# A change to a kernel

A Trainium2 kernel in raw Bass. Each change is traced through the code before it is run; then its result is given, and at the end why.

## The inputs

From the reference program:

~~~python
D_MODEL = 2048
BATCH = 1
SEQ = 256
DEPTH = 1
NSA_HEADS = 16
NSA_KV_GROUPS = 4
NSA_HEAD_DIM = 128
CMP_BLOCK = 32
CMP_STRIDE = 16
SEL_BLOCK = 64
SEL_TOPK = 16
WINDOW = 512
Q_BLOCK = 128
ROPE_THETA = 10000.0
FORCED_SCORE = 1.0e4
SSM_EXPAND = 2
SSM_D_INNER = SSM_EXPAND * D_MODEL
SSM_HEAD_DIM = 64
SSM_HEADS = SSM_D_INNER // SSM_HEAD_DIM
SSM_GROUPS = 8
SSM_STATE = 128
CONV_WIDTH = 4
SSD_CHUNK = 128
XBC_W = SSM_D_INNER + 2 * SSM_GROUPS * SSM_STATE
D_FF = 4 * D_MODEL
EPS = 1e-6
NEG_INF = -1e30
TINY = 1e-30
Q_W = NSA_HEADS * NSA_HEAD_DIM
KV_W = NSA_KV_GROUPS * NSA_HEAD_DIM
NSA_GATE_W = 3 * NSA_HEADS
IN_SIZES = (Q_W, KV_W, KV_W, KV_W, KV_W, KV_W, KV_W, NSA_GATE_W,
            SSM_D_INNER, XBC_W, SSM_HEADS, 2 * D_MODEL)
IN_W = sum(IN_SIZES)
kernel_name = "nsa_mamba2_gated_hybrid_block"
~~~

The reference program's inputs, by name, type and shape:

~~~text
x: float32 [1, 256, 2048]
positions: int32 [1, 256]
norm_mix_w: float32 [1, 2048]
w_in: float32 [1, 2048, 19568]
cmp_pos_k: float32 [1, 32, 128]
cmp_pos_v: float32 [1, 32, 128]
cmp_k_w1: float32 [1, 4096, 128]
cmp_k_w2: float32 [1, 128, 128]
cmp_v_w1: float32 [1, 4096, 128]
cmp_v_w2: float32 [1, 128, 128]
conv_w: float32 [1, 4, 6144]
conv_b: float32 [1, 6144]
dt_bias: float32 [1, 64]
a_log: float32 [1, 64]
ssm_d: float32 [1, 64]
ssm_norm_w: float32 [1, 4096]
w_proj_nsa: float32 [1, 2048, 2048]
w_proj_ssm: float32 [1, 4096, 2048]
w_out: float32 [1, 2048, 2048]
norm_mlp_w: float32 [1, 2048]
w_up: float32 [1, 2048, 8192]
w_down: float32 [1, 8192, 2048]
norm_final_w: float32 [2048]
~~~

## The kernel

This version passes the check below. Parts that the changes do not touch are left out, as marked.

~~~python
from contextlib import ExitStack
import numpy as np
import concourse.bass as bass
from concourse import mybir
F32 = mybir.dt.float32
F32R = mybir.dt.float32r
BF16 = mybir.dt.bfloat16
I32 = mybir.dt.int32
ALU = mybir.AluOpType
ACT = mybir.ActivationFunctionType
AX = mybir.AxisListType
ds = bass.ds
P = 128
S = 256
D = 2048
# ... lines 16 to 29 left out
NC = 512
KT = 16
RING = 4
# ... lines 33 to 41 left out
C_KC, C_VC, C_KS, C_VS, C_KW, C_VW, C_AT = 0, 1, 2, 3, 4, 5, 6
C_PA = C_AT + 16
C_X0 = C_PA + 4
C_L1 = C_X0 + 2
C_PB1 = C_L1 + 8
C_L2 = C_PB1 + 4
C_PB2 = C_L2 + 6
C_WO = C_PB2 + 4
C_MLP = C_WO + 4
C_END = C_MLP + 32
UP, QUAD, TWO = 32, 20, 16
PHASE = UP + 2 * QUAD
G_MLP = 8 * C_MLP
G_END = G_MLP + 3 * PHASE + UP + QUAD + TWO
QUAD_ORDER = ([("n", c, j) for c in range(2) for j in (2, 3, 4, 5)] + [(c, 0, 0) for c in "abpq"] +
              [("n", 0, j) for j in (6, 7)] + [(c, 0, 1) for c in "abpq"] + [("n", 1, j) for j in (6, 7)])
TWO_ORDER = [("n", c, j) for c in range(2) for j in range(8)]
def tiles_of_phase(last):
    tiles, loads = [("n", x // 8, x % 8, x) for x in range(UP)], UP
    for q in range(2):
        for kind, c, j in (TWO_ORDER if last and q else QUAD_ORDER):
# ... lines 63 to 68 stand in the diff
EQ, EPV, EBC = 0, 1, 5
PER_AT = 5
E_X0 = E_AT + 4 * PER_AT + 1
E_L1 = E_X0 + 1
E_L2 = E_L1 + 4
E_PB2 = E_L2 + 3
E_WO = E_PB2 + 4
E_MLP = E_WO + 4
SL_S = ((13, 20, 26, 31),) * 3 + ((13, 17, 21, 25),)
A_MAX, A_EXP, A_SUM, A_MUL, A_TURN, A_PV = 1, 2, 4, 5, 6, 11
SL_Q, SL_BC = 11, (20, 20, 20, 38)
N_SMALL = 16
XA_X0 = C_PA
XA_UP = XA_X0 + 16
SS_WO = 2 + 2 * SG + 8
def build(nc, a, out):
    ctx = ExitStack()
    with ctx:
        def sb(name, shape, dt=F32, c=ctx):
            return c.enter_context(nc.sbuf_tensor(name, shape, dt))
        def sem(name):
            return ctx.enter_context(nc.semaphore(name))
        acc = [[ctx.enter_context(nc.psum_tensor(f"acc{i}{t}", [P, NC], F32)) for t in range(2)] for i in range(2)]
        TR = [ctx.enter_context(nc.psum_tensor(f"tr{b}", [P, NC], F32)) for b in range(2)]
        X6 = ctx.enter_context(nc.psum_tensor("x6", [P, NC], F32))
        X7 = ctx.enter_context(nc.psum_tensor("x7", [P, NC], F32))
        raw = sb("raw", [P, RING, 2, NC])
        hi = sb("hi", [P, RING, 2, NC], F32R)
        lo = sb("lo", [P, RING, 2, NC], F32R)
        LAh = sb("LAh", [P, KT, S], F32R)
        LAl = sb("LAl", [P, KT, S], F32R)
        LBh = sb("LBh", [P, KT, S], F32R)
        LBl = sb("LBl", [P, KT, S], F32R)
        GA = sb("GA", [P, 2, D])
        GB = sb("GB", [P, 2, D])
        BCT = sb("BCT", [P, KT, S])
        H = BCT[:, :, :].rearrange("p a b -> p (a b)").rearrange("p (t n) -> p t n", t=2)
# ... lines 106 to 125 left out
        s_raw = [sem(f"raw{i}") for i in range(RING)]
        s_hi = sem("hi_done")
        s_lo = sem("lo_done")
# ... lines 129 to 215 left out
        s_zg = sem("z_gated")
        s_yn = sem("normed_y_ready")
        s_e3 = sem("y_transposed")
        s_e3a = sem("y_read_by_act")
        s_e3d = sem("y_read_by_dve")
        s_hr = sem("residual_landed")
        s_tb = sem("blocks_turned")
        s_sp = [sem(f"turned_blocks_spread{n}") for n in range(2)]
        s_hw = sem("residual_weighted")
        s_l0 = sem("last_rows_multiplied")
        s_la = sem("last_rows_added")
        s_fr = sem("final_rsqrt_ready")
        s_rt = sem("final_root_ready")
        s_fin = [[sem(f"output_ready{t}{n}") for n in range(2)] for t in range(2)]
        s_wf = sem("final_weights_landed")
        s_out = sem("output_stored")
        s_wt = sem("weight_sums_made")
        s_sf = sem("row_sums_made")
        s_sfh = sem("row_sums_high_parts")
        s_sfl = sem("row_sums_low_parts")
# ... lines 236 to 241 stand in the diff
            sl = j % RING
            if not (isinstance(C, int) and 8 * C + j < RING):
                sp.wait_ge(s_lo, 8 * C + j - RING + 1)
            sp.dma_start(raw[:, sl, :, :], w[:, ds(k0 + 2 * j, 2), ds(c0, NC)]).then_inc(s_raw[sl], 16)
        def load_chunk(sp, C, w, k0, c0):
            for j in range(8):
                load_group(sp, C, j, w, k0, c0)
        def split_hi(act, C, j):
            sl = j % RING
            act.wait_ge(s_raw[sl], 16 * (2 * C + j // RING + 1))
            if not (isinstance(C, int) and 8 * C + j < RING):
                act.wait_ge(s_mm, 8 * C + j - RING + 1)
            act.activation(hi[:, sl, :, :], raw[:, sl, :, :], ACT.Copy).then_inc(s_hi, 1)
        def split_lo(dve, C, j):
            sl = j % RING
            dve.wait_ge(s_hi, 8 * C + j + 1)
            dve.tensor_tensor(lo[:, sl, :, :], raw[:, sl, :, :], hi[:, sl, :, :].bitcast(F32),
                              ALU.subtract).then_inc(s_lo, 1)
        def slots(eng, split, C, n, hooks, last=False):
            for s in range(n):
# ... lines 262 to 275 left out
        def mm_group(pe, g, par, j, Lh, Ll, n=NC):
            sl = g % RING if isinstance(g, int) else j % RING
            if not (isinstance(g, int) and g == 0):
                pe.wait_ge(s_lo, g + 1)
            for kk in range(2):
                k = 2 * j + kk
                if isinstance(g, int) and g == 0 and kk == 1:
                    pe.wait_ge(s_lo, 1)
                for t in range(2):
                    o = acc[par][t][:, 0:n]
                    xh, xl = Lh[:, k, t * P:(t + 1) * P], Ll[:, k, t * P:(t + 1) * P]
                    wh, wl = hi[:, sl, kk, 0:n], lo[:, sl, kk, 0:n]
                    pe.matmul(o, xh, wh, start=(k == 0), stop=False)
                    pe.matmul(o, xh, wl, start=False, stop=False)
                    x = pe.matmul(o, xl, wh, start=False, stop=(k == KT - 1))
            x.then_inc(s_mm, 1)
        def mm_rows(pe, g, par, j, t, Lh, Ll):
            sl = g % RING
            pe.wait_ge(s_lo, g + 1)
            for kk in range(2):
                k = 2 * j + kk
                o, xh, xl = acc[par][t][:, :], Lh[:, k, t * P:(t + 1) * P], Ll[:, k, t * P:(t + 1) * P]
                pe.matmul(o, xh, hi[:, sl, kk, :], start=False, stop=False)
                pe.matmul(o, xh, lo[:, sl, kk, :], start=False, stop=False)
                x = pe.matmul(o, xl, hi[:, sl, kk, :], start=False, stop=(k == KT - 1))
# ... lines 301 to 307 left out
        def pe_turn(pe, e, src, ready=(), banks=None, sm=None):
# ... lines 309 to 313 left out
            for b in range(2):
                for ct in (2 * b, 2 * b + 1):
                    for t in range(2):
                        x = pe.transpose((banks or TR)[b][:, (ct % 2) * S + t * P:(ct % 2) * S + (t + 1) * P],
                                         src[:, t, ct * P:(ct + 1) * P], identf[:, :])
                x.then_inc(sm or s_tr, 1)
        def act_split_t(act, e, Lh, k0, wc=None, banks=None, sm=None, done=None, halves=(0, 1)):
            for b in halves:
                act.wait_ge(sm or s_tr, 2 * e + b + 1)
                for c in range(2):
                    ct = 2 * b + c
                    o = Lh[:, k0 + ct, :] if isinstance(k0, int) else Lh[:, ds(k0 + ct, 1), :]
                    src = (banks or TR)[b][:, c * S:(c + 1) * S]
                    if not isinstance(k0, int):
                        src = src.unsqueeze(1)
                    x = act.activation(o, src, ACT.Copy, scale=wc[:, ct:ct + 1] if wc is not None else 1.0)
                x.then_inc(done or s_tra, 1)
        def dve_split_t(dve, e, Lh, Ll, k0, wc=None, banks=None, sa=None, done=None, halves=(0, 1)):
            for b in halves:
                dve.wait_ge(sa or s_tra, 2 * e + b + 1)
                for c in range(2):
                    ct = 2 * b + c
                    dyn = not isinstance(k0, int)
                    o = Ll[:, ds(k0 + ct, 1), :] if dyn else Ll[:, k0 + ct, :]
                    h = Lh[:, ds(k0 + ct, 1), :] if dyn else Lh[:, k0 + ct, :]
                    src = (banks or TR)[b][:, c * S:(c + 1) * S]
                    if dyn:
                        src = src.unsqueeze(1)
                    if wc is None:
                        x = dve.tensor_tensor(o, src, h.bitcast(F32), ALU.subtract)
                    else:
                        x = dve.scalar_tensor_tensor(o, src, wc[:, ct:ct + 1], h.bitcast(F32), ALU.mult, ALU.subtract)
            x.then_inc(done or s_trd, 1)
        def turn_blocks(dve, n, src):
            for t in range(2):
                x = dve.transpose(TBS[n % 2].rearrange("p (b c t j) -> p t c b j", b=4, c=4, t=2)[:, t, :, :, :],
                                  src[:, t, :].rearrange("p (c i b) -> p c b i", c=4, b=4))
            x.then_inc(s_tb, 1)
        def spread_blocks(eng, n, read):
            eng.wait_ge(s_tb, n + 1)
            eng.wait_ge(s_trd, read)
            for a in range(4):
                eng.dma_start(TSS[n % 2][:, S * a:S * (a + 1)], TBS[n % 2][32 * a:32 * (a + 1), :].rearrange("i (b n) -> i b n", b=4)).then_inc(s_sp[n % 2], 16)
# ... lines 357 to 359 left out
        def tokens(L, k0, n=4):
            return L[:, k0:k0 + n, :].rearrange("p c (t a j) -> p (c t) a j", t=2, a=4)
        def act_split_s(act, n, Lh, k0, wc=None, later=0):
            act.wait_ge(s_sp[n % 2], 64 * (n // 2 + 1) + later)
            if wc is None:
                x = act.activation(tokens(Lh, k0), spread(n), ACT.Copy)
            else:
                for ct in range(4):
                    x = act.activation(tokens(Lh, k0 + ct, 1), spread(n, ct), ACT.Copy, scale=wc[:, ct:ct + 1])
            x.then_inc(s_tra, 2)
        def dve_split_s(dve, n, e, Lh, Ll, k0, wc=None):
            dve.wait_ge(s_tra, 2 * e + 2)
            if wc is None:
                x = dve.tensor_tensor(tokens(Ll, k0), spread(n), tokens(Lh, k0).bitcast(F32), ALU.subtract)
            else:
                for ct in range(4):
                    for t in range(2):
                        x = dve.scalar_tensor_tensor(tokens(Ll, k0 + ct, 1)[:, t, :, :], spread(n, ct)[:, t, :, :], wc[:, ct:ct + 1],
                                                     tokens(Lh, k0 + ct, 1)[:, t, :, :].bitcast(F32), ALU.mult, ALU.subtract)
# ... lines 379 to 386 left out
        def view(size, pattern=None, **kw):
            v = early[:, used[0]:used[0] + size]
            used[0] += size
            assert used[0] <= KT * S
# ... lines 391 to 406 left out
        def V_(t, b):
            return V3[:, b, :] if t == 0 else (GB, GA)[b][:, 1, D - NC:D]
# ... lines 409 to 450 left out
            return K[:, :, b * P:(b + 1) * P].rearrange("p k (a j) -> p k a j", a=4)
        def spread_keys(m, n=4):
            return flat_y.rearrange("p (a m j) -> p m a j", a=4, j=32)[:, m:m + n, :, :]
        post = ExitStack()
        XTOK = sb("XTOK", [P, 2, NC], c=post)
        XDS = Y[:, 1, :]
        NWs = sb("NWs", [P, 4], c=post)
        NAs = sb("NAs", [P, 2, 8], c=post)
        W = sb("W", [P, 8, 2, P], c=post)
        TB = sb("TB", [P, 2 * NC], c=post)
        YT = sb("YT", [P, NC], c=post)
        scan_only = ExitStack()
        XDT = sb("XDT", [P, 2, NC], c=scan_only)
        ZT = sb("ZT", [P, 2, NC], c=scan_only)
        scan_only.close()
        mlp_only = ExitStack()
        LSh = sb("LSh", [P, 4, S], F32R, c=mlp_only)
        LSl = sb("LSl", [P, 4, S], F32R, c=mlp_only)
        mlp_only.close()
        TS = W[:, 0:4, :, :].rearrange("p h c l -> p (h c l)")
        TSS = (TS, XTOK[:, :, :].rearrange("p t n -> p (t n)"))
# ... lines 472 to 478 stand in the diff
        flat_th = TH.rearrange("p a s -> p (a s)")
        CBB = flat_th[:, 0:3 * P].rearrange("p (n l) -> p n l", n=3)
        ST = flat_th[:, NC:2 * NC]
        XD = XTOK
        MG = (Y, XR)
        PT = XDT
        XS = XC.rearrange("p a s -> p (a s)")
        ZR = XR
        block = ctx.enter_context(nc.Block())
        def heads4(x):
            return x.rearrange("p (h d) -> p h d", h=4)
        def heads8(x):
            return x.rearrange("p (h d) -> p h d", h=8)
        w1v = (GA, GB)
        UB = (TR, acc[1])
        SMG = GA[:, 0, 0:KT * 3 * NH].rearrange("p (k n) -> p k n", k=KT)
        SMD = GA[:, 1, 0:KT * SH].rearrange("p (k n) -> p k n", k=KT)
        SMT = TH.rearrange("p a s -> p (a s)")[0:SMALL, 0:S]
        x_rows = a["x"][0].rearrange("(t p) d -> p t d", p=P)
        PART = (((slice(0, 1024),), (slice(1024, D),)), ((slice(0, 640), slice(640, 1280)), (slice(1280, 1664), slice(1664, D))))
# ... lines 499 to 501 left out
        def _(sp):
            def load_x(n):
                sp.dma_start(GA[:, :, NC * n:NC * (n + 1)], x_rows[:, :, NC * n:NC * (n + 1)]).then_inc(s_x[n], 16)
            load_x(0)
            load_group(sp, C_KC, 0, w_in, 0, KC0)
            load_group(sp, C_KC, 1, w_in, 0, KC0)
            load_x(1)
            load_group(sp, C_KC, 2, w_in, 0, KC0)
            load_x(2)
            load_group(sp, C_KC, 3, w_in, 0, KC0)
            load_x(3)
            for j in (4, 5, 6, 7):
                load_group(sp, C_KC, j, w_in, 0, KC0)
# ... lines 515 to 518 left out
            w_dn = a["w_down"].rearrange("(k p) c -> p k c", p=P)
            for C, c0 in ((C_VC, VC0), (C_KS, KS0), (C_VS, VS0), (C_KW, KW0), (C_VW, VW0)):
                load_chunk(sp, C, w_in, 0, c0)
            with sp.Fori(0, NG) as i:
                for k, c0 in enumerate((0, XBC0 + DI, GATE0, GATE0 + D)):
                    load_chunk(sp, C_AT + 4 * i + k, w_in, 0, c0 + NC * i)
            with sp.Fori(0, 2) as i:
                for k in range(2):
                    load_chunk(sp, C_PA + 2 * i + k, w_na, 0, 2 * NC * i + NC * k)
            load_chunk(sp, C_X0, w_in, 0, XBC0)
            load_chunk(sp, C_X0 + 1, w_in, 0, Z0)
            with sp.Fori(0, 4) as i:
                load_chunk(sp, C_L1 + 2 * i, w_in, 0, XBC0 + NC + NC * i)
                load_chunk(sp, C_L1 + 2 * i + 1, w_in, 0, Z0 + NC + NC * i)
            with sp.Fori(0, 2) as i:
                for k in range(2):
                    load_chunk(sp, C_PB1 + 2 * i + k, w_ss, 0, 2 * NC * i + NC * k)
            with sp.Fori(0, 3) as i:
                load_chunk(sp, C_L2 + 2 * i, w_in, 0, XBC0 + 5 * NC + NC * i)
                load_chunk(sp, C_L2 + 2 * i + 1, w_in, 0, Z0 + 5 * NC + NC * i)
            for s, (c, j) in enumerate(PAIR):
                sp.wait_ge(s_lo, 8 * C_PB2 + s - RING + 1)
                sp.dma_start(raw[:, s % RING, :, :],
                             w_ss[:, KT + 2 * j:KT + 2 * j + 2, NC * c:NC * (c + 1)]).then_inc(s_raw[s % RING], 16)
            for n in range(2, 4):
                load_chunk(sp, C_PB2 + n, w_ss, KT, NC * n)
            for n in range(4):
                load_chunk(sp, C_WO + n, w_ou, 0, NC * n)
            def load_phase(sp, i):
                before = [(x - RING, "n") for x in range(RING)]
                if i:
                    m = len(TILES[i - 1])
                    before = [(x - m, t[0]) for x, t in enumerate(TILES[i - 1]) if t[0] not in "pq"][-RING:]
                for x, (kind, c, j, d) in enumerate(TILES[i]):
# ... lines 553 to 558 stand in the diff
                    else:
                        c0 = NC * (c - 4 + (kind == "b"))
                        src = w_dn[:, KT * i + 2 * j:KT * i + 2 * j + 2, c0:c0 + NC]
                    sp.dma_start(raw[:, d % RING, :, :], src).then_inc(s_raw[d % RING], 16)
                    before.append((x, kind))
            for i in range(0, 4):
                load_phase(sp, i)
            for t, n, k in ((0, 1, 0), (0, 0, 0), (1, 0, 0), (1, 1, 0), (1, 0, 1)):
                sp.wait_ge(s_fin[t][n], k + 1)
                sp.dma_start(out_rows[:, t, PART[t][n][k]], GB[:, t, PART[t][n][k]]).then_inc(s_out, 16)
            sp.wait_ge(s_out, 96)
        @block.gpsimd
        def _(pool):
            def rms(n, width, o):
                pool.wait_ge(s_ss, n)
                pool.tensor_tensor(VV[:, 0:2], SS[:, 0:2], inv[:, 0:2] if width == D else inv[:, 2:4], ALU.mult)
                pool.drain()
                pool.tensor_scalar(VV[:, 0:2], VV[:, 0:2], EPS, None, ALU.add)
                pool.drain()
                pool.tensor_tensor(o, VV[:, 0:2], mhalf[:, 0:2], ALU.pow)
                pool.drain().then_inc(s_pow, 1)
# ... lines 580 to 626 left out
            for n, w in enumerate(("cmp_k_w1", "cmp_v_w1")):
# ... lines 628 to 630 left out
                for q in range(4):
                    pool.wait_ge(s_lo, 8 * n + 2 * q + 4)
# ... lines 633 to 713 left out
                if t:
                    gate_z(t - 1)
                    skip_term(t - 1)
                stage_conv(m, 4 * t)
                load_rows(t)
                rms(2 + 2 * t, NC, RS[:, 0:2])
                spread_rows(t)
                stage_scan(t)
            for t in range(8):
                scan_iteration(t, 4 + t)
            gate_z(7)
            skip_term(7)
            rms(18, NC, RS[:, 0:2])
            pool.wait_ge(s_ey, 8)
            for t in range(2):
                pool.dma_start(H[:, t, :], x_rows[:, t, :]).then_inc(s_hr, 16)
            for n in range(4):
                spread_blocks(pool, n, E_PB2 + max(n - 1, 0))
            pool.dma_start(GA[:, 0, :], a["norm_final_w"].partition_broadcast(P)).then_inc(s_wf, 16)
            for n in range(4):
# ... lines 734 to 741 stand in the diff
                for _ in range(n):
                    pe.transpose(X7[:, 0:P], identf[:, :], identf[:, :])
            pe.wait_ge(s_idn, 1)
            warm(9)
            pe.wait_ge(s_nw, 16)
            pe.transpose(X6[:, 0:16], NAT[0:16, 4, :], identf[0:16, 0:16]).then_inc(s_colp, 1)
            def turn_x(n):
                free = [(s_tra, 2 * n - 2), (s_trd, n - 1)] if n > 1 else []
                pe_turn(pe, E_U + n, GA[:, :, NC * n:NC * (n + 1)], [(s_x[n], 16)] + free, banks=UB[n % 2], sm=s_tr)
            def small(q):
                pe.wait_ge(s_sml, 2)
                o = X7[0:SMALL, 0:S]
                for k in range(4 * q, 4 * q + 4):
                    wh, wl = LBh[:, k, 0:SMALL], LBl[:, k, 0:SMALL]
                    pe.matmul(o, wh, LAh[:, k, :], start=(k == 0), stop=False)
                    pe.matmul(o, wh, LAl[:, k, :], start=False, stop=False)
                    x = pe.matmul(o, wl, LAh[:, k, :], start=False, stop=(k == KT - 1))
                if q == 3:
                    x.then_inc(s_smm, 1)
            def turn_columns():
# ... lines 762 to 965 left out
            def mlp_group(g, par, j, Lh, Ll, t_first=(False, False), last=False):
                sl = g % RING
                pe.wait_ge(s_lo, g + 1)
                for kk in range(2):
                    k = 2 * j + kk
                    for t in range(2):
                        o = acc[par][t][:, :]
                        xh, xl = Lh[:, k, t * P:(t + 1) * P], Ll[:, k, t * P:(t + 1) * P]
                        wh, wl = hi[:, sl, kk, :], lo[:, sl, kk, :]
# ... lines 975 to 983 left out
            def product(o, xh, xl, g, kk, start, stop):
                sl = g % RING
                pe.matmul(o[:, :], xh, hi[:, sl, kk, :], start=start, stop=False)
                pe.matmul(o[:, :], xh, lo[:, sl, kk, :], start=False, stop=False)
                return pe.matmul(o[:, :], xl, hi[:, sl, kk, :], start=False, stop=stop)
            def seven_products(g, u, p0, p1):
# ... lines 990 to 994 left out
                pe.wait_ge(s_lo, g + 1)
                product(B1, *rows(0, 0), g, 0, one, two)
                product(acc[p0][0], *rows(0, 1), g, 1, False, two).then_inc(s_mm, 1)
                pe.wait_ge(s_lo, g + 2)
                product(acc[p1][0], *sums(4), g + 1, 1, False, False).then_inc(s_mm, 1)
                pe.wait_ge(s_lo, g + 3)
                product(B5, *sums(1), g + 2, 0, one, two)
                product(B7, *sums(3), g + 2, 1, one, two).then_inc(s_mm, 1)
                pe.wait_ge(s_lo, g + 4)
                product(B6, *sums(2), g + 3, 0, one, two)
                product(acc[p0][1], *rows(1, 1), g + 3, 1, False, two).then_inc(s_mm, 1)
            def four_blocks(i, q):
                g, C = G_MLP + PHASE * i + UP + QUAD * q, C_MLP + 8 * i + 4 + 2 * q
                p0, p1 = C % 2, (C + 1) % 2
                pe.wait_ge(s_acc, C - 1)
                for y, (kind, c, j) in enumerate(QUAD_ORDER):
                    if kind == "a":
# ... lines 1012 to 1016 left out
                    elif kind == "n":
                        if c == 0 and j == 6:
                            pe.wait_ge(s_trd, E_MLP + 4 * i + 4)
# ... lines 1020 to 1032 left out
            for i in range(0, 4):
                C, g = C_MLP + 8 * i, G_MLP + PHASE * i
                for k in range(4):
                    pe.wait_ge(s_acc, C + k - 1)
                    mlp_chunk(g + 8 * k, (C + k) % 2, LBh, LBl, {6: [(s_trd, E_MLP)]})
# ... lines 1038 to 1044 left out
        def _(act):
            def take(C, par, o, n=NC, func=ACT.Copy, scale=RSX[:, 0:1]):
                act.wait_ge(s_mm, 8 * C + 8)
                act.activation(o, acc[par][0][:, 0:n], func, scale=scale).then_inc(s_xa, 1)
            def copy_t(e, o):
                act.wait_ge(s_tr, 2 * e + 1)
                act.activation(o, TR[0][:, :].rearrange("p (a s) -> p a s", a=2) if len(o.shape) == 3 else
                               TR[0][:, :].rearrange("p (a k n) -> p a k n", a=2, k=2), ACT.Copy).then_inc(s_tra, 2)
            act.dma_start(NAT[0:16, 4, :], a["norm_mix_w"].rearrange("(k p) -> k p", p=P)).then_inc(s_nw, 16)
            act.wait_ge(s_const, 1)
            act.activation(SS2[:, 0, 0:1], mhalf[:, 0:1], ACT.Copy)
# ... lines 1056 to 1059 left out
            act.wait_ge(s_raw[0], 16)
            act.activation(hi[:, 0, 0, :], raw[:, 0, 0, :], ACT.Copy).then_inc(s_g0h, 1)
            act.activation(hi[:, 0, 1, :], raw[:, 0, 1, :], ACT.Copy).then_inc(s_hi, 1)
# ... lines 1063 to 1077 left out
            def small_hi():
                act.wait_ge(s_smw, 32)
                act.activation(LBh[:, :, 0:3 * NH], SMG, ACT.Copy).then_inc(s_smh, 1)
                act.activation(LBh[:, :, 3 * NH:SMALL], SMD, ACT.Copy).then_inc(s_smh, 1)
            def copy_small():
                act.wait_ge(s_smm, 1)
                act.activation(SMT, X7[0:SMALL, 0:S], ACT.Copy).then_inc(s_smt, 1)
            def gates_dt():
                act.wait_ge(s_smt, 2)
                act.activation(SM[:, 0, :], X6[:, 0:SMALL], ACT.Copy, scale=RSX[:, 0:1])
# ... lines 1088 to 1097 left out
            def copy_cumsums():
                act.wait_ge(s_att, 1)
                act.activation(ACST, X6[0:SH, S:2 * S], ACT.Copy).then_inc(s_atc, 1)
# ... lines 1101 to 1104 left out
            def first_half(n):
                act.wait_ge(s_cmp, n + 1)
                act.activation(CHF[0:NG * NCMP, :], X7[0:NG * NCMP, P:2 * P], ACT.Copy).then_inc(s_cpa, 1)
# ... lines 1108 to 1117 left out
            def copy_keys(n):
                act.wait_ge(s_ksp, 64 * n + 64)
                for g in (0, 2):
                    x = act.activation(key_tokens(n, g), spread_keys(2 * g), ACT.Copy)
# ... lines 1122 to 1126 left out
            def exps(n):
# ... lines 1128 to 1130 left out
                for k in range(4):
                    b = k % 2
                    o = probs(k)
                    src = X6[:, S * b:S * (b + 1)] if k < 2 else X7[:, P * b:P * (b + 1)]
                    act.activation(o, src, ACT.Exp, scale=SCALE, bias=NM[:, k:k + 1], accum_out=SUM[:, k:k + 1])
                act.activation(EC[:, :, :], SCB[:, :, :], ACT.Exp).then_inc(s_ex, 1)
            def scale_probs(n):
                act.wait_ge(s_rs, n + 1)
                for k in range(4):
                    x = act.activation(probs(k), probs(k), ACT.Copy, scale=SUM[:, k:k + 1])
                x.then_inc(s_p, 1)
            def query_high(i, e):
                for b in range(2):
                    act.wait_ge(s_tr, 2 * e + b + 1)
                    act.activation(LBh[:, 4 * i + 2 * b:4 * i + 2 * b + 2, :], TR[b][:, :].rearrange("p (a s) -> p a s", a=2),
                                   ACT.Copy).then_inc(s_tra, 1)
            def head_out(h, e):
                act.wait_ge(s_tr, 2 * e + 2)
                act.activation(LBh[:, h, :], TR[0][:, 0:S], ACT.Copy).then_inc(s_tra, 2)
            def conv(e, m):
                act.wait_ge(s_cw, 2 * m + 2)
                act.wait_ge(s_xs, m + 1)
                for b in range(2):
                    act.wait_ge(s_tr, 2 * e + b + 1)
                    act.activation(TH[:, 2 * b:2 * b + 2, :], TR[b][:, :].rearrange("p (a s) -> p a s", a=2), ACT.Copy)
# ... lines 1156 to 1162 left out
            def conv_spread(m):
# ... lines 1164 to 1167 left out
                act.activation(tokens(TH, 0), v, ACT.Copy)
# ... lines 1169 to 1183 left out
            for i in range(NG):
                C, e = C_AT + 4 * i, E_AT + PER_AT * i
                hk, late = late, {}
                for s, f in ((7, lambda C=C: take(C, C_AT % 2, XR[:, 0, :])),
# ... lines 1188 to 1193 left out
                             (31, lambda C=C, i=i: gate_first(C + 3, (C_AT + 1) % 2, GB, NC * i)),
                             (31, lambda C=C, i=i: gate_second(C + 3, GB, NC * i))):
# ... lines 1196 to 1210 left out
            def token_rows(g):
                act.wait_ge(s_xsp, 64 * g + 64)
                v = XS.rearrange("p (a t c i) -> p t c a i", a=4, t=2, c=4)
                for t in range(2):
                    x = act.activation(XTOK[:, t, :].rearrange("p (c a i) -> p c a i", c=4, a=4), v[:, t, :, :, :], ACT.Copy)
# ... lines 1216 to 1223 left out
            def scan_state(g):
                act.wait_ge(s_st, g + 1)
                act.activation(ST[:, :], X7[:, :], ACT.Copy).then_inc(s_stc, 1)
# ... lines 1227 to 1230 left out
            def scan_norm(g):
                act.wait_ge(s_pow, g + 3)
                for t in range(2):
                    x = act.activation(Y[:, t, :], Y[:, t, :], ACT.Copy, scale=RS[:, t:t + 1])
                act.drain().then_inc(s_yn, 1)
            def scan_split(g, k0):
                act.wait_ge(s_pg, g + 1)
                act_split_t(act, g, LBh, k0, NWs, banks=(X6, X7), sm=s_e3, done=s_e3a)
            def scan_hooks(g, k0):
                hooks = {1: [lambda: token_rows(g), lambda: scan_exp(g, 0)], 2: [lambda: scan_exp(g, 1)], 4: [lambda: scan_state(g)]}
                if g == 7:
                    hooks.update({7: [lambda: scan_squares(g)], 8: [lambda: scan_norm(g)], 10: [lambda: scan_split(g, k0)]})
                else:
                    hooks.update({5: [lambda: copy_channels(2 * g + 1)], 7: [lambda: copy_channels(2 * g + 2)], 9: [lambda: scan_squares(g)],
                                  10: [lambda: scan_norm(g)], 12: [lambda: scan_split(g, k0)]})
                return hooks
            def copy_channels(n):
                act.wait_ge(s_yc, n)
                act.activation(YT[:, :], X7[:, :], ACT.Copy).then_inc(s_yt, 1)
# ... lines 1250 to 1253 left out
            def scan_iteration(C, par, e, m, g=None, k0=None):
                hk = scan_hooks(g, k0) if g is not None else {}
# ... lines 1256 to 1268 left out
            slots(act, split_hi, C_PB2, 16, hk)
            slots(act, split_hi, C_PB2 + 2, 8, {3: [lambda: act_split_s(act, 0, LAh, 0)], 6: [lambda: act_split_s(act, 1, LAh, 4)]})
            slots(act, split_hi, C_PB2 + 3, 8, {5: [lambda: act_split_s(act, 2, LAh, 8)]})
            def residual_squares(C, n):
                act.wait_ge(s_acc, C + 1)
                for t in range(2):
                    act.activation(XC[:, 2 * t:2 * t + 2, :].rearrange("p a s -> p (a s)"), H[:, t, NC * n:NC * (n + 1)],
                                   ACT.Square, accum_out=SS2[:, t, n:n + 1]).then_inc(s_ss, 1)
            for n in range(4):
                w = COLS[:, CN2 + 4 * n - 4:CN2 + 4 * n]
                slots(act, split_hi, C_WO + n, 8,
                      {4 + (n > 0): [lambda: act_split_s(act, n + 3, LBh, 4 * n - 4, w) if n else act_split_s(act, 3, LAh, 12)], 7: [lambda: residual_squares(C_WO + n, n)]})
            def first_rows(g, par):
                act.wait_ge(s_pow, 11)
                act.wait_ge(s_mm, g)
                act.activation(XR[:, 0, :], acc[par][0][:, :], ACT.Relu, scale=RS[:, 2:3]).then_inc(s_xa, 1)
            def square_rows(n):
                act.wait_ge(s_acc, C_MLP + 8 * (n // 4) + n % 4 + 1)
                act.activation(Y[:, :, :], XR[:, :, :], ACT.Square).then_inc(s_sq, 1)
            def split_tile(i, x):
                kind, c, u, d = TILES[i][x]
# ... lines 1290 to 1297 stand in the diff
                    act.activation(hi[:, sl, k0:2, :], raw[:, d % RING, k0:2, :], ACT.Copy).then_inc(s_hi, 1)
            def copy_first(u, done):
                act.wait_ge(s_mm, done)
                if u:
                    act.wait_ge(s_ux, u)
                act.activation(U2, B1[:, :], ACT.Copy).then_inc(s_uc, 1)
            def row_sums(i):
                act.wait_ge(s_sf, i + 1)
                act.activation(LSh[:, :, :], SF, ACT.Copy).then_inc(s_sfh, 1)
            def phase_slots(i, hk):
                n = PHASE if i != LAST else PHASE - 4
                for s in range(n):
                    x = s + LEAD
                    if x < n:
                        split_tile(i, x)
                    elif i != LAST:
                        split_tile(i + 1, x - n)
                    for h in hk.get(s, ()):
                        h()
            def mlp(i, first=False):
                g, e = G_MLP + PHASE * i, E_MLP + 4 * i
                hk = {}
                for k in range(4):
                    hk[8 * k + 7] = [lambda k=k: first_rows(g + 8 * k + 8, (C_MLP + k) % 2), lambda k=k: square_rows(4 * i + k)]
                    hk[8 * k + 11] = [lambda k=k: act_split_s(act, 8 + k, LAh, 4 * k, later=128 * i)]
                hk[14] = [lambda: row_sums(i)]
                for q in range(1 if i == LAST else 2):
                    hk[UP + QUAD * q + 17] = [lambda q=q: copy_first(2 * i + q, g + UP + QUAD * q + 18)]
                if i == LAST:
                    hk[UP + QUAD + 3] = [lambda: act.wait_ge(s_hq, 7), lambda: residual_squares(C_END - 4, 0)]
                    hk[UP + QUAD + 4] = [lambda: act.wait_ge(s_ss, SS_WO + 2), lambda: residual_squares(C_END - 3, 1)]
                    hk[UP + QUAD + 7] = [lambda: act.wait_ge(s_ss, SS_WO + 4), lambda: residual_squares(C_END - 2, 2)]
# ... lines 1330 to 1337 left out
            mlp(LAST)
            for t in range(2):
                act.wait_ge(s_la, t + 1)
                act.activation(XC[:, 2 * t:2 * t + 2, :].rearrange("p a s -> p (a s)"), H[:, t, 3 * NC:4 * NC],
# ... lines 1342 to 1346 left out
                for cols in PART[t][1]:
                    act.activation(GB[:, t, cols], GB[:, t, cols], ACT.Copy, scale=RS[:, t:t + 1]).then_inc(s_fin[t][1], 1)
            act.wait_ge(s_fin[1][1], 2)
            act.dma_start(out_rows[:, 1, PART[1][1][1]], GB[:, 1, PART[1][1][1]]).then_inc(s_out, 16)
        @block.vector
        def _(dve):
# ... lines 1353 to 1378 left out
            dve.tensor_tensor(lo[:, 0, 0, :], raw[:, 0, 0, :], hi[:, 0, 0, :].bitcast(F32), ALU.subtract).then_inc(s_g0l, 1)
            dve.wait_ge(s_hi, 1)
            dve.tensor_tensor(lo[:, 0, 1, :], raw[:, 0, 1, :], hi[:, 0, 1, :].bitcast(F32), ALU.subtract).then_inc(s_lo, 1)
# ... lines 1382 to 1454 left out
            def cumsums():
# ... lines 1456 to 1458 left out
                dve.tensor_tensor(DST[:, :], X6[:, P:P + SH], ACS[:, 0, :], ALU.subtract).then_inc(s_dts, 1)
# ... lines 1460 to 1486 left out
            def key_copy():
# ... lines 1488 to 1490 left out
                dve.tensor_tensor(KCL[:, :, 0:NCMP], X6[:, P:P + NG * NCMP].rearrange("p (g j) -> p g j", g=NG),
                                  KG[:, :, 0, 2 * P:2 * P + NCMP].bitcast(F32), ALU.subtract).then_inc(s_kcr, 1)
# ... lines 1493 to 1499 left out
            def small_lo():
                for n, (c0, c1, src) in enumerate(((0, 3 * NH, SMG), (3 * NH, SMALL, SMD))):
                    dve.wait_ge(s_smh, n + 1)
                    dve.tensor_tensor(LBl[:, :, c0:c1], src, LBh[:, :, c0:c1].bitcast(F32), ALU.subtract).then_inc(s_sml, 1)
# ... lines 1504 to 1518 left out
            def copy_keys(n):
                dve.wait_ge(s_kh, n + 1)
                dve.wait_ge(s_smm, 1)
                for g in range(NG):
                    if n == 0:
                        dve.tensor_copy(key_low(g)[:, 0, 2 * P:2 * P + CROW], KCL[:, g, :])
                    dve.tensor_tensor(key_of_tokens(n, key_low(g)), spread_keys(2 * g, 2), key_of_tokens(n, KG[:, g, :, :]).bitcast(F32),
                                      ALU.subtract)
# ... lines 1527 to 1577 left out
            def query_low(i, e):
                for b in range(2):
                    r = slice(4 * i + 2 * b, 4 * i + 2 * b + 2)
                    dve.wait_ge(s_tra, 2 * e + b + 1)
                    x = dve.tensor_tensor(LBl[:, r, :], TR[b][:, :].rearrange("p (a s) -> p a s", a=2), LBh[:, r, :].bitcast(F32), ALU.subtract)
                x.then_inc(s_trd, 1)
            def head_out(h, e):
                dve.wait_ge(s_tra, 2 * e + 2)
                dve.tensor_tensor(LBl[:, h, :], TR[0][:, 0:S], LBh[:, h, :].bitcast(F32),
                                  ALU.subtract).then_inc(s_trd, 1)
# ... lines 1588 to 1605 left out
            for i in range(NG):
                C, e = C_AT + 4 * i, E_AT + PER_AT * i
                hk, late = late, {}
                for s, f in ((7, lambda C=C: take_rope(C, C_AT % 2, C + 1)),
# ... lines 1610 to 1618 left out
                             (31, lambda C=C, i=i: take(C + 3, (C_AT + 1) % 2, GB[:, 1, NC * i:NC * (i + 1)], C + 4)),
                             (31, lambda i=i: gate_out(GB, NC * i, 2 * i + 1))):
# ... lines 1621 to 1647 left out
            def scan_split(g, k0):
                dve.wait_ge(s_pg, g + 1)
                dve_split_t(dve, g, LBh, LBl, k0, NWs, banks=(X6, X7), sa=s_e3a, done=s_e3d)
# ... lines 1651 to 1671 left out
            def scan_hooks(g, k0):
                a, b, c = (5, 6, 10) if g == 7 else (6, 8, 13)
                return {0: [lambda: scan_first(g)], 1: [lambda: scan_inputs(g)],
                        2: [lambda: scan_w(g, 0)], 3: [lambda: scan_w(g, 1)], a: [lambda: scan_y0(g)], b: [lambda: scan_y1(g)],
                        c: [lambda: scan_split(g, k0)]}
# ... lines 1677 to 1694 left out
            def scan_iteration(C, par, m, xa, g=None, k0=None):
                hk = scan_hooks(g, k0) if g is not None else {}
# ... lines 1697 to 1704 left out
            def add_gated(groups, par, cols, o, T):
                dve.wait_ge(s_mm, groups)
                for t in range(2):
                    x = dve.tensor_tensor(T[:, t, :], acc[par][t][:, :], GB[:, t, cols], ALU.mult)
# ... lines 1709 to 1735 left out
            def add_residual(C, par, n):
                dve.wait_ge(s_mm, 8 * C + 8)
                for t in range(2):
                    x = dve.tensor_tensor(H[:, t, NC * n:NC * (n + 1)], acc[par][t][:, :], H[:, t, NC * n:NC * (n + 1)], ALU.add)
                x.then_inc(s_acc, 1)
            def turn_residual(n):
                dve.drain()
                turn_blocks(dve, n, H[:, :, NC * n:NC * (n + 1)])
# ... lines 1744 to 1748 left out
                           dve_split_s(dve, 3, E_PB2 + 3, LAh, LAl, 12)],
                       7: [lambda: add_residual(C_WO + n, (C_WO + n) % 2, n), lambda: turn_residual(n)]})
            def row_variance(n):
                dve.wait_ge(s_ss, n)
                dve.tensor_reduce(SS[:, 0:2], SS2[:, :, :], AX.X, ALU.add)
                dve.drain()
                dve.tensor_scalar(VV[:, 0:2], SS[:, 0:2], 1.0 / D, EPS, ALU.mult, ALU.add).then_inc(s_v, 1)
            row_variance(SS_WO)
            def mlp_rows(n, m, par, xa):
                dve.wait_ge(s_xa, xa)
                dve.wait_ge(s_pow, 11)
                dve.tensor_scalar(XR[:, 1, :], acc[par][1][:, :], RS[:, 3:4], 0.0, ALU.mult, ALU.max).then_inc(s_acc, 1)
                dve.wait_ge(s_sq, m + 1)
                turn_blocks(dve, n, Y)
            def weigh(k):
                dve.wait_ge(s_wf, 16)
                dve.drain()
                cols = slice(NC * k, NC * (k + 1))
                dve.tensor_tensor(GB[:, :, cols], H[:, :, cols], GA[:, 0:1, cols].broadcast_to([P, 2, NC]), ALU.mult)
                dve.drain().then_inc(s_hw, 1)
# ... lines 1769 to 1800 stand in the diff
            def add_blocks(g, C, n):
                dve.wait_ge(s_mm, g)
                dve.drain()
                for t in range(2):
                    x = dve.tensor_tensor(H[:, t, NC * n:NC * (n + 1)], acc[C % 2][t][:, :], H[:, t, NC * n:NC * (n + 1)], ALU.add)
                x.then_inc(s_acc, 1)
            def first_sums(n, u):
                h = H[:, 0, NC * n:NC * (n + 1)]
                dve.drain()
                dve.tensor_tensor(h, B1[:, :], h, ALU.add)
                dve.wait_ge(s_uc, u)
                dve.tensor_tensor(U2, B6[:, :], U2, ALU.add)
            def second_sums():
                dve.drain()
                dve.tensor_tensor(U3, B7[:, :], U2, ALU.add)
                dve.tensor_tensor(U4, B5[:, :], U2, ALU.add)
            def third_sums(n):
# ... lines 1818 to 1828 stand in the diff
                par = C_MLP + 2 * q
                at = lambda s, h: (hk if s < PHASE else late).setdefault(s % PHASE, []).append(h)
                at(b + 17, lambda: add_blocks(g + 18, par, n))
                at(b + 18, lambda: first_sums(n, 2 * i + q + 1))
                at(b + 19, lambda: add_blocks(g + QUAD, par + 1, n + 1))
                at(b + 20, second_sums)
                at(b + 21, lambda: third_sums(n))
                at(b + 22, lambda: fourth_sums(n))
                at(b + 22, lambda: dve.drain().then_inc(s_hq, 1))
            def phase_slots(i, hk):
                n = PHASE if i != LAST else PHASE - 4
                for s in range(n):
                    x = s + LEAD
                    if x < n:
                        split_tile(i, x)
                    elif i != LAST:
                        split_tile(i + 1, x - n)
                    for h in hk.get(s, ()):
                        h()
            def mlp(i, before, first=False):
                C, g, e = C_MLP + 8 * i, G_MLP + PHASE * i, E_MLP + 4 * i
                hk, late = before, {}
                for k in range(4):
                    hk[8 * k + 7] = [lambda k=k: mlp_rows(k, 4 * i + k, (C_MLP + k) % 2, XA_UP + 4 * i + k + 1)]
# ... lines 1853 to 1856 left out
                if i == LAST:
                    hk[UP + QUAD + 3] = [lambda: weigh(0), lambda: weigh(1)]
                    hk[UP + QUAD + 7] = [lambda: add_blocks(G_END - 8, C_END - 2, 2), lambda: weigh(2)]
# ... lines 1860 to 1885 left out
            for t, done, v in ((0, s_l0, 1), (1, s_mm, G_END)):
                dve.wait_ge(done, v)
                dve.tensor_tensor(H[:, t, c3], acc[(C_END - 1) % 2][t][:, :], H[:, t, c3], ALU.add).then_inc(s_la, 1)
                dve.drain()
                dve.tensor_tensor(GB[:, t, c3], H[:, t, c3], GA[:, 0, c3], ALU.mult).then_inc(s_hw, 1)
                last_variance(t)
                root_inverse(t)
                for cols in PART[t][0]:
                    dve.tensor_scalar(GB[:, t, cols], GB[:, t, cols], RS[:, t:t + 1], None, ALU.mult).then_inc(s_fin[t][0], 1)
_INS = ["x", "positions", "norm_mix_w", "w_in", "cmp_pos_k", "cmp_pos_v", "cmp_k_w1", "cmp_k_w2", "cmp_v_w1",
        "cmp_v_w2", "conv_w", "conv_b", "dt_bias", "a_log", "ssm_d", "ssm_norm_w", "w_proj_nsa", "w_proj_ssm",
        "w_out", "norm_mlp_w", "w_up", "w_down", "norm_final_w"]
_WHOLE = ("x", "positions", "norm_final_w")
def kernel(**inputs):
# ... lines 1900 to 1903 left out
    for name in _INS:
# ... lines 1905 to 1908 left out
        args[name] = nc.dram_tensor(name, v.shape, mybir.dt.from_np(v.dtype), kind="ExternalInput").ap()
    inv = (np.float32(10000.0) ** (-np.arange(0, HD, 2, dtype=np.float32) / np.float32(HD))).astype(np.float32)
    arrays["inv_freq"] = inv
    args["inv_freq"] = nc.dram_tensor("inv_freq", inv.shape, F32, kind="ExternalInput").ap()
    out = nc.dram_tensor("out", (1, S, D), F32, kind="ExternalOutput").ap()
# ... lines 1914 to 1916 left out
~~~

## The check

Each version is built for the chip and then run in the instruction-level simulator with its race detector on. The run must end, and the outputs must be finite and agree with the reference within bounds. A version can fail by a data race, a semaphore race, a deadlock, NaN or inf, wrong values, a read of memory that it has not written, or a refusal by the build. The simulator fills memory that was never written with NaN and refuses most reads of bytes that still belong to an earlier tile.

## Change 1, to the kernel above

~~~diff
--- before.py
+++ after.py
@@ -63,6 +63,8 @@
             tiles.append((kind, 4 + 2 * q + (c if kind == "n" else 0), j, loads))
             loads += kind not in "pq"
     return tiles
+def unit_group(n):
+    return PHASE * (n // 4) + UP + QUAD * (n // 2 % 2) + QUAD_ORDER.index(("a", 0, n % 2))
 TILES = [tiles_of_phase(i == 3) for i in range(4)]
 LAST = 3
 E_U, E_KC, E_VC, E_AT = 0, 4, 5, 6
@@ -236,6 +238,8 @@
         s_ux = sem("product_banks_read")
         s_hq = sem("four_blocks_added")
         s_sq = sem("squared_rows_ready")
+        s_tl = sem("first_weight_rows_landed")
+        s_ta = sem("second_weight_rows_added")
         s_uc = sem("first_product_copied")
         w_in = a["w_in"].rearrange("(k p) c -> p k c", p=P)
         def load_group(sp, C, j, w, k0, c0):
@@ -472,7 +476,8 @@
         TBS = (TB[:, :], W[:, 4:8, :, :].rearrange("p h c l -> p (h c l)"))
         post.close()
         SF = TH
-        TQ = GB[:, 0, :].rearrange("p (n k c) -> p n k c", n=2, k=2)
+        TP = [GB[:, n, 0:2 * NC].rearrange("p (k c) -> p k c", k=2) for n in range(2)]
+        TQ = GB[:, 0, 2 * NC:4 * NC].rearrange("p (k c) -> p k c", k=2)
         U3, U5, U2, U4 = (GA[:, 1, NC * n:NC * (n + 1)] for n in range(4))
         U35 = GA[:, 1, 0:2 * NC].rearrange("p (n c) -> p n c", n=2)
         B1, B6, B7, B5 = TR[0], TR[1], X6, X7
@@ -553,6 +558,14 @@
                     if kind in "pq":
                         continue
                     x0, kind0 = before[d]
+                    for u in range(2):
+                        if d >= UP and (d - UP) % TWO == 4 + 4 * u and not (i == LAST and d >= UP + TWO):
+                            q = (d - UP) // TWO
+                            n = 4 * i + 2 * q + u
+                            if n >= 2:
+                                sp.wait_ge(s_lo, G_MLP + unit_group(n - 2) + 3)
+                            sp.dma_start(TP[n % 2], w_dn[:, KT * i + 2 * u, 2 * NC * q:2 * NC * q + 2 * NC].rearrange(
+                                "p (k c) -> p k c", k=2)).then_inc(s_tl, 16)
                     sp.wait_ge(s_lo, G_MLP + PHASE * i + x0 + (2 if kind0 == "a" else 1))
                     if c < 4:
                         src = w_up[:, 2 * j:2 * j + 2, D * i + NC * c:D * i + NC * c + NC]
@@ -734,8 +747,16 @@
                 spread_blocks(pool, 4 + n, E_WO + n - 1)
             pool.wait_ge(s_v, 1)
             pool.tensor_tensor(RS[:, 2:4], VV[:, 0:2], mhalf[:, 0:2], ALU.pow).then_inc(s_pow, 1)
-            for n in range(16):
-                spread_blocks(pool, 8 + n, E_MLP + n - 1)
+            w_pl = a["w_down"].rearrange("(k p) c -> p k c", p=P)
+            for i in range(4):
+                for n in range(4 * i, 4 * i + 4):
+                    spread_blocks(pool, 8 + n, E_MLP + n - 1)
+                for q in range(2 if i < LAST else 1):
+                    for u in range(2):
+                        n = 4 * i + 2 * q + u
+                        pool.wait_ge(s_tl, 16 * n + 16)
+                        pool.dma_start(TP[n % 2], w_pl[:, KT * i + 2 * u:KT * i + 2 * u + 2, 2 * NC * q + NC:2 * NC * q + 2 * NC],
+                                       accum_op=ALU.add).then_inc(s_ta, 16)
         @block.tensor
         def _(pe):
             def warm(n):
@@ -1290,8 +1311,12 @@
                 g, sl = G_MLP + PHASE * i + x, x % RING
                 act.wait_ge(s_mm, g - RING + 1)
                 if kind in "pq":
-                    act.wait_ge(s_wt, 8 * i + 2 * (c - 4) + 2 * u + (1 if kind == "p" else 2))
-                    act.activation(hi[:, sl, :, :], TQ[:, int(kind == "q"), :, :], ACT.Copy).then_inc(s_hi, 1)
+                    n = 4 * i + c - 4 + u
+                    if kind == "p":
+                        act.wait_ge(s_ta, 16 * n + 16)
+                    else:
+                        act.wait_ge(s_wt, n + 1)
+                    act.activation(hi[:, sl, :, :], TP[n % 2] if kind == "p" else TQ, ACT.Copy).then_inc(s_hi, 1)
                 else:
                     act.wait_ge(s_raw[d % RING], 16 * (2 * C_MLP + 16 * i + d // RING + 1))
                     k0 = 1 if kind == "b" else 0
@@ -1769,32 +1794,28 @@
             def split_tile(i, x):
                 kind, c, u, d = TILES[i][x]
                 g, sl = G_MLP + PHASE * i + x, x % RING
-                n = 8 * i + 2 * (c - 4) + 2 * u
-                if kind == "a":
-                    sa, landed = d % RING, 16 * (2 * C_MLP + 16 * i + d // RING + 1)
-                    dve.wait_ge(s_lo, g - 1)
-                    dve.wait_ge(s_raw[sa], landed)
-                    dve.wait_ge(s_raw[sa + 1], landed)
-                    dve.tensor_tensor(TQ[:, 0, :, :], raw[:, sa + 1, :, :], raw[:, sa:sa + 2, 0, :], ALU.subtract).then_inc(s_wt, 1)
+                n = 4 * i + c - 4 + u
                 if kind == "b":
                     sa = d % RING - 1
-                    dve.wait_ge(s_wt, n + 1)
-                    dve.tensor_tensor(TQ[:, 1, 0, :], TQ[:, 0, 1, :], raw[:, sa, 0, :], ALU.add)
+                    dve.wait_ge(s_lo, g - 1)
+                    dve.wait_ge(s_raw[sa], 16 * (2 * C_MLP + 16 * i + d // RING + 1))
+                    dve.wait_ge(s_ta, 16 * n + 16)
+                    dve.tensor_tensor(TQ[:, 0, :], TP[n % 2][:, 1, :], raw[:, sa, 0, :], ALU.add)
                     dve.drain()
-                    dve.tensor_tensor(TQ[:, 1, 1, :], raw[:, sa, 1, :], TQ[:, 1, 0, :], ALU.subtract).then_inc(s_wt, 1)
+                    dve.tensor_tensor(TQ[:, 1, :], raw[:, sa, 1, :], TQ[:, 0, :], ALU.add).then_inc(s_wt, 1)
                 dve.wait_ge(s_hi, g + 1)
                 k0 = 1 if kind == "b" else 0
-                src = TQ[:, int(kind == "q"), :, :] if kind in "pq" else raw[:, d % RING, k0:2, :]
+                src = TP[n % 2] if kind == "p" else TQ if kind == "q" else raw[:, d % RING, k0:2, :]
                 dve.tensor_tensor(lo[:, sl, k0:2, :], src, hi[:, sl, k0:2, :].bitcast(F32), ALU.subtract).then_inc(s_lo, 1)
             def row_sums(i):
                 r = [TSS[0].rearrange("p (a q r j) -> p r q a j", q=2, r=4, j=32)[:, n, :, :, :] for n in range(4)]
                 o = [SF[:, n, :].rearrange("p (q a j) -> p q a j", q=2, a=4) for n in range(4)]
-                dve.tensor_tensor(o[0], r[1], r[3], ALU.add)
-                dve.tensor_tensor(o[2], r[0], r[1], ALU.subtract)
-                dve.drain()
-                dve.tensor_tensor(o[1], o[0], r[0], ALU.subtract)
-                dve.drain()
-                dve.tensor_tensor(o[3], r[2], o[1], ALU.subtract).then_inc(s_sf, 1)
+                dve.tensor_tensor(o[0], r[1], r[3], ALU.subtract)
+                dve.tensor_tensor(o[2], r[0], r[1], ALU.add)
+                dve.drain()
+                dve.tensor_tensor(o[1], r[3], o[2], ALU.subtract)
+                dve.drain()
+                dve.tensor_tensor(o[3], r[2], o[1], ALU.add).then_inc(s_sf, 1)
             def row_sums_low(i):
                 dve.wait_ge(s_sfh, i + 1)
                 dve.tensor_tensor(LSl[:, :, :], SF, LSh[:, :, :].bitcast(F32), ALU.subtract).then_inc(s_sfl, 1)
@@ -1818,11 +1839,12 @@
                 h = H[:, 0, NC * n + NC:NC * n + 2 * NC]
                 dve.drain()
                 dve.tensor_tensor(U5, B5[:, :], U3, ALU.add).then_inc(s_ux, 1)
-                dve.tensor_tensor(h, h, U4, ALU.add)
+                dve.tensor_tensor(h, h, U4, ALU.subtract)
             def fourth_sums(n):
-                h = H[:, 1, NC * n:NC * n + 2 * NC].rearrange("p (n c) -> p n c", n=2)
-                dve.drain()
-                dve.tensor_tensor(h, h, U35, ALU.add)
+                h, k = (H[:, 1, NC * m:NC * m + NC] for m in (n, n + 1))
+                dve.drain()
+                dve.tensor_tensor(h, h, U3, ALU.subtract)
+                dve.tensor_tensor(k, k, U5, ALU.add)
             def quad_hooks(hk, late, i, q):
                 b, C, n = UP + QUAD * q, C_MLP + 8 * i + 4 + 2 * q, 2 * q
                 g = G_MLP + PHASE * i + b
~~~

### Trace

1. The diff, hunk by hunk.
 - `unit_group(n)` gives the group index of unit n's "a" tile.
 - New semaphores `s_tl` and `s_ta`, one of each.
 - `TQ` shrinks to `GB[:, 0, 1024:2048]`. New `TP[n]` is `GB[:, n, 0:1024]`, viewed as [P, 2, 512].
 - `load_phase` on the SP queue gets one extra load into `TP[n % 2]` per unit, incrementing `s_tl`.
 - The pool interleaves accumulating DMAs into `TP[n % 2]`, incrementing `s_ta`, with its `spread_blocks` calls.
 - The ACT `split_tile` reads `TP` or `TQ`, waiting on `s_ta` or `s_wt`.
 - The DVE `split_tile` drops the "a" block and builds `TQ` from `TP` and `raw`.
 - `row_sums`, `third_sums` and `fourth_sums` change signs.

2. `unit_group`. In `QUAD_ORDER` the "a" tiles stand at 8 and 14. So n=0 gives 32+8=40, n=1 gives 46, n=2 gives 60, n=4 gives PHASE+40=112. The tiles b, p, q follow at +1, +2, +3. The wait `s_lo >= G_MLP + unit_group(n - 2) + 3` therefore means that the p tile of unit n-2 has its low part. By then ACT has read `TP` for the high part, and DVE has read it for b and p. The overwrite two units later is covered.

3. Can that SP wait deadlock? A quad has 16 loads: a at offset 8, b at 9, a at 12, b at 13. The loads of `TP` stand at offsets 4 and 8. At d=UP+20, n=2 needs s_lo at group 42. The preceding ring wait, for load UP+19, already asked for load UP+15, group UP+19=51. The wait is already satisfied. n=3 at UP+24 needs group 48, also past. No cycle comes from here. In the last phase `d >= UP + TWO` stops after n=13, matching the pool's `range(... else 1)`.

4. Does the pool starve its spreads? The four spreads of phase i wait on turns made in slots 7, 15, 23, 31 and on `s_trd` up to E_MLP+4i+2, before the first b tile's reads. Afterwards it waits for loads that SP issues without needing the pool's next spread. No cycle is visible; `LEAD` is among the left-out lines.

5. Algebra, with A = rows and B = weights. The old sums identify r0=A11, r1=A21, r2=A12, r3=A22. New: S1=A21-A22, S3=A11+A21, S2=A22-S3, S4=A12+S2. The first DMA puts [B11, B12] in `TP`; the accumulate adds [B12, B22]. So T1=B11+B12 and T3=B12+B22. DVE makes T2=T3+B11 and T4=B21+T2.
 - U2 = A11·B11+S2·T2. U3 = U2+S3·T3 = A22·T2-A21·B11. `acc[p0][1]` holds A22·T4, and subtracting U3 leaves A22·B21+A21·B11: right.
 - U4 = U2+S1·T1 = A22·B22-A21·B22-A11·(B12+B22). S4·B22-U4 = A12·B22+A11·B12: right.
 - U5 = U3+S1·T1 = A22·B22+A21·B12, added to the second block: right.
 The values close.

6. Reads by DVE. For b, `sa = d % RING - 1`: load 41 gives slot 1, so sa=0, and load 45 likewise, with a and b in one `d // RING`. The wait on `s_raw[sa]` names the right count, and the b tile waits `s_ta >= 16n+16` in the code. SP does not overwrite the a slot before x0+2, that is after b's low part. `s_wt` now rises once per unit and q waits for n+1: consistent. TQ's earlier q reads on DVE are covered by its own `dve.wait_ge(s_lo, g - 1)`, and the q low part waited for ACT's high part.

7. `GB` from elsewhere. `weigh(0)` and `weigh(1)` write columns 0 to 1024 at slot 55, after the last quad's splits. `weigh(2)` covers part of TQ later. The earlier gate reads by DVE precede dozens of s_lo increments that SP has waited for before d=36. The new accumulating DMA is issued from gpsimd, the only issuer the Trainium skill's DMA page allows for accumulate, and source and destination are both fp32.

8. Now `s_tl`. SP does `sp.dma_start(TP[n % 2], ...).then_inc(s_tl, 16)` for n=0 at offset 4 and for n=1 at offset 8. The pool does `pool.wait_ge(s_tl, 16 * n + 16)`. Is load 0 known to have landed when load 1 is issued? Neither load waits when n<2. Between them SP issues data loads 36 to 39, whose waits are on `s_lo` for loads 32 to 35, groups UP to UP+3. Those groups are plain "n" tiles: they never wait on `s_ta`, `s_tl` or the pool. Nothing on SP waits for `s_tl`.
 So both loads may be in flight together, each raising the one semaphore by 16. The wait for 16 can be met by shares of load 1 while part of load 0 is outstanding. The DMA page of the Trainium skill says exactly this: two DMAs in flight on one semaphore can satisfy the first's wait early, completion is not FIFO per issuing engine, and each in-flight slot needs its own semaphore.

9. A middle pair: n=2 and n=3. The load of n=2 waits on unit 0's p tile, that of n=3 on unit 1's. Unit 1's p tile waits for `s_ta` 32, which does not need load 2. The pair is again unordered. By contrast n and n+2 are ordered through `s_ta`, ACT, DVE and `s_lo`; the two parities share one counter and break this.

10. `s_ta` likewise: the pool issues accumulate 0, then waits only `s_tl >= 32`, then issues accumulate 1. ACT's `act.wait_ge(s_ta, 16)` for unit 0 can be met by increments of accumulate 1. Printed neighbours avoid this: `s_raw` has one semaphore per ring slot, and `s_sp[n % 2]` one per parity with four DMAs collected to their full 64.

11. Weighing. Algebra, buffer reuse and progress close. The defect is in the counting semaphores: waits on `s_tl` and `s_ta` can be met by different DMAs' increments, with no happens-before between them. Typical timing would probably still land load 0 first, so the values might come out right, but a detector of unordered increments meets the fault on every schedule, from the first pair on. The unordered TP accesses that follow are a consequence of the same loose waits. The forecast is a semaphore race; the remaining chance is that the detector takes DMAs of one queue as finishing in order.

Verdict before the run: it fails with a semaphore race (chance of passing: 17 in 100).

### Result

The version failed with a semaphore race.

~~~text
SemaphoreRace: Pool (I-2274) waits for semaphore $224 first_weight_rows_landed >= 16, which can be met by SP (I-1221) (incremented it to 16) and also by SP (I-1230) (incremented it to 32): on hardware the wait may pass after either.
~~~

## Trying a fix

Step 8 found this fault: `first_weight_rows_landed` is `s_tl`, and the Pool's wait for 16 can be met by either SP load, I-1221 (16) or I-1230 (32). Step 10 names the twin slip in `s_ta`. The repair gives each parity of `TP` its own `s_tl` and `s_ta`.

~~~diff
--- before.py
+++ after.py
@@ -239,6 +239,6 @@
         s_hq = sem("four_blocks_added")
         s_sq = sem("squared_rows_ready")
-        s_tl = sem("first_weight_rows_landed")
-        s_ta = sem("second_weight_rows_added")
+        s_tl = [sem(f"first_weight_rows_landed{n}") for n in range(2)]
+        s_ta = [sem(f"second_weight_rows_added{n}") for n in range(2)]
         s_uc = sem("first_product_copied")
         w_in = a["w_in"].rearrange("(k p) c -> p k c", p=P)
@@ -566,5 +566,5 @@
                                 sp.wait_ge(s_lo, G_MLP + unit_group(n - 2) + 3)
                             sp.dma_start(TP[n % 2], w_dn[:, KT * i + 2 * u, 2 * NC * q:2 * NC * q + 2 * NC].rearrange(
-                                "p (k c) -> p k c", k=2)).then_inc(s_tl, 16)
+                                "p (k c) -> p k c", k=2)).then_inc(s_tl[n % 2], 16)
                     sp.wait_ge(s_lo, G_MLP + PHASE * i + x0 + (2 if kind0 == "a" else 1))
                     if c < 4:
@@ -755,7 +755,7 @@
                     for u in range(2):
                         n = 4 * i + 2 * q + u
-                        pool.wait_ge(s_tl, 16 * n + 16)
+                        pool.wait_ge(s_tl[n % 2], 16 * (n // 2) + 16)
                         pool.dma_start(TP[n % 2], w_pl[:, KT * i + 2 * u:KT * i + 2 * u + 2, 2 * NC * q + NC:2 * NC * q + 2 * NC],
-                                       accum_op=ALU.add).then_inc(s_ta, 16)
+                                       accum_op=ALU.add).then_inc(s_ta[n % 2], 16)
         @block.tensor
         def _(pe):
@@ -1314,5 +1314,5 @@
                     n = 4 * i + c - 4 + u
                     if kind == "p":
-                        act.wait_ge(s_ta, 16 * n + 16)
+                        act.wait_ge(s_ta[n % 2], 16 * (n // 2) + 16)
                     else:
                         act.wait_ge(s_wt, n + 1)
@@ -1800,5 +1800,5 @@
                     dve.wait_ge(s_lo, g - 1)
                     dve.wait_ge(s_raw[sa], 16 * (2 * C_MLP + 16 * i + d // RING + 1))
-                    dve.wait_ge(s_ta, 16 * n + 16)
+                    dve.wait_ge(s_ta[n % 2], 16 * (n // 2) + 16)
                     dve.tensor_tensor(TQ[:, 0, :], TP[n % 2][:, 1, :], raw[:, sa, 0, :], ALU.add)
                     dve.drain()
~~~

Units run from 0 to 13 without a gap, so each parity counts 16 per unit and `16 * (n // 2) + 16` fits. Load n+2 follows the low part of unit n's p tile, hence both waits on `s_ta` and the Pool's wait on `s_tl`; accumulate n+2 follows load n+2. Two more semaphores are taken, and number 224 leaves room below 256. A fault in left-out lines, over `GB` or the Pool's order, remains the main risk. Chance of passing: 80 in 100.

The patched version passed the check.

The run confirms that with both splits the race is gone and the values agree; it was not run on a chip. The patch cures the fault: each wait now counts only loads or accumulates of its own parity. It gives up no overlap, only two more semaphores. The `s_ta` part, tested only together with the `s_tl` part, is not proven needed by a run. The forecast's worry about left-out lines did not come true.

## Why change 1 failed

The rule is that, among the increments of DMAs on one semaphore, an increment which a wait for at least a count did not count is safe only when it is ordered after the wait, or after the increments that the wait counted. The guard on `s_lo` gives that order between units n-2 and n, but not between neighbours. Before the change no DMA wrote `TQ`: DVE built both halves from `raw`, under the per-slot `s_raw` semaphores and its own `s_wt`.

The outputs on a chip could be wrong: the Trainium skill's page "DMA: Bandwidth & Descriptors" states that DMA completion is not FIFO per issuing engine and reports stale reads when two DMAs in flight share a semaphore. An accumulate starting before its base rows land could give wrong sums.

The trace in hindsight. The verdict before the run was right, and step 8 decided it. Step 5 recounts: with T1=B11+B12 and T3=B12+B22, its expanded U3, U4 and U5 and the four output blocks are right. Groups 40, 46, 60 and 112, and ring loads 32 to 35 before load 40, recount too. The patched version's pass settles the doubts of steps 3, 4, 5 and 7 for the simulator; step 4 rested on the left-out `LEAD`. Step 10's second race, on `s_ta`, was never reported.

To carry over. When a change adds DMAs into two alternating buffers, check for each wait that every increment it does not count is ordered after the wait or after the increments it counts. Several DMAs may share a semaphore in flight when the wait counts them all, as `s_sp[n % 2]` does with its four DMAs and 64. A reuse guard two units back orders each parity, not neighbouring units.
